# A change to a kernel

A Trainium2 kernel in Tile for eight cores. Each change is traced through the code before it is run; then its result is given, and at the end why.

## The inputs

From the reference program:

~~~python
D_MODEL = 1024
BATCH = 1
SEQ = 512
DEPTH = 1
HEAD_DIM = 64
A_HEADS = 8
A_WIDTH = A_HEADS * HEAD_DIM
DECAY_LORA = 64
ICLR_LORA = 64
GATE_LORA = 160
GN_EPS = 64e-5
B_HEADS = 8
B_WIDTH = B_HEADS * HEAD_DIM
MOBA_BLOCK = 256
MOBA_TOP_K = 3
MOBA_Q_CHUNK = 16
FFN_HIDDEN = ((8 * D_MODEL // 3 + 255) // 256) * 256
RMS_EPS = 1e-6
SHIFT_WIDTH = 3 * A_WIDTH + DECAY_LORA + ICLR_LORA + GATE_LORA
PROJ_WIDTH = SHIFT_WIDTH + 3 * B_WIDTH + 2 * D_MODEL
kernel_name = "hybrid_rwkv7_moba_gated_block"
_drawn_inputs = setup_float32
def setup_float32(seed: int = 0) -> dict:
    key = jax.random.key(0)
    ks = jax.random.split(key, 22)
    L = DEPTH
    f32 = jnp.float32
    def nrm(k, shape, scale):
        return jax.random.normal(k, shape, f32) * scale
    return {
        "x": nrm(ks[0], (BATCH, SEQ, D_MODEL), 1.0),
        "norm_mix_g": 1.0 + nrm(ks[1], (L, D_MODEL), 0.02),
        "w_in": nrm(ks[2], (L, D_MODEL, PROJ_WIDTH), D_MODEL ** -0.5),
        "mu_shift": jax.random.uniform(ks[3], (L, SHIFT_WIDTH), f32),
        "w0": jax.random.uniform(ks[4], (L, A_WIDTH), f32, -6.0, 0.0),
        "w_decay_up": nrm(ks[5], (L, DECAY_LORA, A_WIDTH), 0.5 * DECAY_LORA ** -0.5),
        "a0": nrm(ks[6], (L, A_WIDTH), 0.5),
        "w_iclr_up": nrm(ks[7], (L, ICLR_LORA, A_WIDTH), ICLR_LORA ** -0.5),
        "w_gate_up": nrm(ks[8], (L, GATE_LORA, A_WIDTH), GATE_LORA ** -0.5),
        "k_k": 0.85 + nrm(ks[9], (L, A_WIDTH), 0.05),
        "k_a": 1.0 + nrm(ks[10], (L, A_WIDTH), 0.05),
        "r_k": nrm(ks[11], (L, A_HEADS, HEAD_DIM), 0.1),
        "ln_x_w": 1.0 + nrm(ks[12], (L, A_WIDTH), 0.02),
        "ln_x_b": nrm(ks[13], (L, A_WIDTH), 0.02),
        "w_up_a": nrm(ks[14], (L, A_WIDTH, D_MODEL), A_WIDTH ** -0.5),
        "w_up_b": nrm(ks[15], (L, B_WIDTH, D_MODEL), B_WIDTH ** -0.5),
        "w_o": nrm(ks[16], (L, D_MODEL, D_MODEL), D_MODEL ** -0.5),
        "norm_ffn_g": 1.0 + nrm(ks[17], (L, D_MODEL), 0.02),
        "w_ffn_in": nrm(ks[18], (L, D_MODEL, 2 * FFN_HIDDEN), D_MODEL ** -0.5),
        "w_ffn_out": nrm(ks[19], (L, FFN_HIDDEN, D_MODEL), FFN_HIDDEN ** -0.5),
        "norm_final_g": 1.0 + nrm(ks[20], (D_MODEL,), 0.02),
    }
def setup_float32(seed=0):
    import zlib
    import numpy as np
    out = dict(_drawn_inputs(seed))
    spreads = {}
    factors = {'norm_mix_g': 3.801,
     'w_decay_up': 7.212,
     'k_k': 27.079,
     'k_a': 3.041,
     'ln_x_w': 61.998,
     'ln_x_b': 59.278,
     'norm_ffn_g': 11.659,
     'norm_final_g': 8.763}
    for name, (base, spread) in spreads.items():
        noise = np.random.default_rng([zlib.crc32(name.encode()), seed]).standard_normal(out[name].shape)
        drawn = base * np.exp(spread * noise) if base else spread * noise
        out[name] = __import__('jax').numpy.asarray(drawn.astype(out[name].dtype))
    for name, factor in factors.items():
        out[name] = (out[name] * factor).astype(out[name].dtype)
    return out
def setup_inputs():
    return {k: jnp.asarray(v).astype(jnp.bfloat16) for k, v in setup_float32(0).items()}
~~~

## The kernel

This version passes the check below. Parts that the changes do not touch are left out, as marked.

~~~python
import contextlib
import ml_dtypes
import numpy as np
import concourse.bass as bass
from concourse import mybir
BF = mybir.dt.bfloat16
F = mybir.dt.float32
ALU = mybir.AluOpType
ACT = mybir.ActivationFunctionType
KAPPA = 0.5 * float(np.exp(-0.5))
GROUPS = [list(range(8))]
def input_shard_spec():
    eight = ("core_a", "core_b", "hbm")
    spec = {"x": (None, eight, None), "w_ffn_out": (None, eight, None), "r_k": (None, eight, None)}
    for n in ("w0", "a0", "k_k", "k_a", "ln_x_w", "ln_x_b"):
        spec[n] = (None, eight)
    for n in ("w_decay_up", "w_iclr_up"):
        spec[n] = (None, None, eight)
    return spec
def _consts():
    p = np.arange(128)
    c = {}
    c["ident"] = np.eye(128)
    same = (p[:, None] // 64) == (p[None, :] // 64)
# ... lines 25 to 51 left out
def kernel(tc, ins, outs):
# ... lines 53 to 55 left out
    with contextlib.ExitStack() as st:
        sb = st.enter_context(tc.sbuf_pool(name="sb", bufs=1))
        pp = st.enter_context(tc.psum_pool(name="pp", bufs=1))
        cnt = [0]
        def S(shape, dt=BF, name=None, tag=None, bufs=1):
            cnt[0] += 1
            nm = f"{name or 's'}_{cnt[0]}"
            return sb.tile(shape, dt, name=nm, tag=tag or nm, bufs=bufs)
        BUFS = {"pj": 3, "ch": 4, "tp": 1}
        def PM(tag, shape=(128, 512), dt=F):
            cnt[0] += 1
            return pp.tile(list(shape), dt, name=f"{tag}_{cnt[0]}", tag=tag, bufs=BUFS[tag])
        sync, act, dve, pe, pool = nc.sync, nc.scalar, nc.vector, nc.tensor, nc.gpsimd
        mm = pe.matmul
        def load(dst, src, **kw):
            sync.dma_start(out=dst, in_=src, **kw)
        def colv(ap):
            return ap.rearrange("(p o) -> p o", o=1)
        xt = S([64, 1024], name="xt")
# ... lines 75 to 79 left out
        def C(k):
            o, n = ccol[k]
            return cst[:, o : o + n]
# ... lines 83 to 85 left out
        g2 = S([128, 8], name="g2")
        w_in = ins["w_in"][0].rearrange("(k p) c -> p k c", p=128)
        def cols(base, n=64):
            return w_in[:, :, bass.ds(pid * n + base, n)]
        wl = S([128, 8, 128], name="wl")
        load(wl[:], w_in[:, :, 1536:1664])
        wkr = S([128, 8, 128], name="wkr")
        load(wkr[:, :, 0:64], cols(512))
        load(wkr[:, :, 64:128], cols(0))
        prm = S([128, 12], name="prm")
        prf = S([128, 12], F, name="prf")
        pool.memset(prm[:], 0.0)
        mu = ins["mu_shift"][0]
        load(prm[0:64, 0:3], mu[0:1536].rearrange("(a h c) -> h c a", a=3, h=8)[bass.ds(pid, 1)].rearrange("h c a -> (h c) a"), allow_slow_non_contiguous=True)
        load(prm[:, 8:9], colv(mu[1536:1664]))
        for j, n in enumerate(("w0", "a0", "k_k", "k_a")):
            pool.dma_start(out=prm[0:64, 3 + j : 4 + j], in_=colv(ins[n][0]))
        wda = S([128, 64], name="wda")
        load(wda[0:64], ins["w_decay_up"][0])
        load(wda[64:128], ins["w_iclr_up"][0])
        man2 = tc.manual_schedule(engines={mybir.EngineType.PE, mybir.EngineType.Activation, mybir.EngineType.DVE, mybir.EngineType.Pool})
        man2.__enter__()
        dz = S([128, 512], name="dz")
        dve.memset(dz[:, 0:256], 0.0)
        pool.memset(dz[:, 256:512], 0.0)
        wm = PM("pj")
        def warm(n, cols_=512):
            for _ in range(n):
                mm(wm[:, 0:cols_], dz[:, 0:128], dz[:, 0:cols_], start=True, stop=True)
        warm(6)
        halfneg = S([128, 4], F, name="halfneg")
        pool.memset(halfneg[:], -0.5)
        KA = S([128, 512], name="KA")
        QA = S([128, 512], name="QA")
        mugd = S([128, 2], name="mugd")
        c21 = S([128, 2], F, name="c21")
        rmask = S([128, 256], BF, name="rmask")
        dve.memset(rmask[:], 1.0)
        dve.memset(rmask[:].rearrange("p (c t) -> p c t", t=64)[:, :, 0:1], 0.0)
        dve.memset(KA[64:128, :], 0.0)
        dve.memset(KA[64:65, :], 1.0)
        dve.memset(QA[64:128, :], 0.0)
        dve.memset(QA[96:98, :], 1.0)
        pool.memset(mugd[:], 0.0)
        pool.memset(c21[64:128, :], -0.5)
        Pt = [S([128, 4, 65], BF, name="Pt") for _ in range(2)]
        VB = [S([128, 2, 65], BF, name="VB") for _ in range(2)]
        for n in range(2):
            pool.memset(Pt[n][:, :, 0:1], 1.0)
            pool.memset(VB[n][:, :, 64:65], 1.0)
        hT = S([128, 9, 512], name="hT", tag="hT")
        dve.memset(hT[:, 0, :], 0.0)
        identf = S([128, 128], F, name="identf")
        pool.tensor_copy(identf[:], ident)
        onec = S([128, 1], name="onec")
        pool.memset(onec[:], 1.0)
        junk = S([64, 2, 512], BF, name="junk")
        ss1 = S([64, 2], F, name="ss1")
        act.activation(junk[:, 0, :], xt[:, 0:512], ACT.Square, scale=1.0 / 32, accum_out=ss1[:, 0:1])
        dve.scalar_tensor_tensor(junk[:, 1, :], xt[:, 512:1024], 1.0 / 1024, xt[:, 512:1024], ALU.mult, ALU.mult, accum_out=ss1[:, 1:2])
        ptx = PM("tp", (128, 8, 64), BF)
        for k in range(8):
            pe.transpose(ptx[:, k, :], xt[:, 128 * k : 128 * k + 128], ident[0:64, 0:64])
        ms1 = S([64, 1], F, name="ms1")
        dve.scalar_tensor_tensor(ms1[:], ss1[:, 1:2], 1e-6, ss1[:, 0:1], ALU.add, ALU.add)
        rs1 = S([64, 1], F, name="rs1")
        pool.tensor_tensor(rs1[:], ms1[:], halfneg[0:64, 0:1], ALU.pow)
        xg = S([128, 8, 64], F, name="xg")
        dve.tensor_tensor(xg[:], ptx[:], g1[:].unsqueeze(2).to_broadcast([128, 8, 64]), ALU.mult)
        xoT = S([128, 8, 64], name="xoT")
        act.copy(xoT[:], ptx[:])
        pbc = PM("ch", (128, 64))
        mm(pbc[:], rs1[:].to_broadcast([64, 128]), identf[0:64, 0:64])
        hTo = S([128, 8, 64], name="hTo")
        dve.tensor_tensor(hTo[:], xg[:], pbc[:].unsqueeze(1).to_broadcast([128, 8, 64]), ALU.mult)
        warm(11)
        def exchange(dst, src, **pat):
            with tc.collective(replica_groups=GROUPS, shared_outs=[dst], sems=1) as cc:
                (recv,) = cc.sems
                inc = cc.remote_dma_broadcast_einops(dst, src, remote_sem=recv, **pat)
                cc.wait_inc(recv, inc, acquire=[dst])
        exchange(hT[:, 1:9], hTo[:].rearrange("p k t -> p (k t)"), repeat="R p f -> S p R f")
        hTv = hT[:, 1:9].rearrange("p r (k t) -> p k r t", t=64)
        scr = S([1, 8], name="scr")
        pairf = S([128, 128], F, name="pairf")
        pa_ = np.arange(128)
        pairnp = ((pa_[:, None] % 32 == pa_[None, :] % 32) & (pa_[:, None] // 64 == pa_[None, :] // 64)).astype(np.float32)
        pdram = nc.inline_tensor(pairnp, name="pairs")
        load(scr[:], hTo[0:1, 0, 0:8])
        wvv = S([128, 8, 192], name="wvv")
        wvr = S([128, 8, 64], name="wvr")
        muv = S([128, 64], name="muv")
        wqk = S([128, 8, 128], name="wqk")
        load(wvr[:], cols(1024))
        load(muv[:], mu[bass.ds(pid * 64 + 1024, 64)].partition_broadcast(128))
        load(wvv[:, :, 64:128], cols(2848))
        lo = ccol["neg_qk"][0]
# ... lines 183 to 185 left out
        load(cst[:, lo:], cdram[:, lo:])
        hpv = S([128, 8], name="hpv")
        load(hpv[:], hT[:, bass.ds(pid, 1), :].rearrange("p o (k t) -> p (o k) t", t=64)[:, :, 63], allow_slow_non_contiguous=True)
        pos = np.arange(512)
        al = np.zeros((8, 2, 512), np.float32)
        for h in range(8):
            al[h, 0] = (pos % 256) * 2.0 ** -(h + 1)
            al[h, 1] = (pos // 256) * 256 * 2.0 ** -(h + 1)
        aldram = nc.inline_tensor(al.astype(ml_dtypes.bfloat16), name="alibi")
        load(KA[96:98, :], aldram[bass.ds(pid, 1)].rearrange("o r t -> (o r) t"))
        rkc = S([64, 1], name="rkc")
        load(rkc[:], colv(ins["r_k"][0].flatten()))
        lnw = S([128, 64], name="lnw")
        lnb = S([128, 64], name="lnb")
        load(lnw[:], ins["ln_x_w"][0].partition_broadcast(128))
        load(lnb[:], ins["ln_x_b"][0].partition_broadcast(128))
        wgd = S([128, 8, 160], name="wgd")
        load(wgd[:], w_in[:, :, 1664:1824])
        load(mugd[:, 0:1], colv(mu[1664:1792]))
        load(mugd[0:32, 1:2], colv(mu[1792:1824]))
        wgu = S([128, 512], name="wgu")
        wgu2 = S([32, 512], name="wgu2")
        load(wgu[:], ins["w_gate_up"][0][0:128])
        load(wgu2[:], ins["w_gate_up"][0][128:160])
        wgt = S([128, 8, 2, 128], name="wgt")
        for j in range(2):
            load(wgt[:, :, j, :], cols(3360 + 1024 * j, 128))
        wup = S([128, 8, 1024], name="wup", tag="wup")
        for r in range(0, 8, 2):
            for j, nm in enumerate(("w_up_a", "w_up_b")):
                load(wup[64 * j : 64 * j + 64, r : r + 2], ins[nm][0].rearrange("(r p) c -> p r c", p=64)[:, r : r + 2])
        load(g2[:], ins["norm_ffn_g"][0].rearrange("(k p) -> p k", p=128), allow_slow_non_contiguous=True)
        wo = S([128, 8, 1024], name="wo")
        for k in range(0, 8, 2):
            load(wo[:, k : k + 2], ins["w_o"][0].rearrange("(k p) c -> p k c", p=128)[:, k : k + 2])
# ... lines 221 to 230 left out
        for p_ in range(2):
            for h in range(2):
                o = 64 * p_ + 32 * h
                load(gf[o : o + 32, :], ins["norm_final_g"][512 * h : 512 * h + 512].partition_broadcast(32))
        dve.tensor_copy(prf[:], prm[:])
        dve.tensor_copy(prf[64:128, 3:6], prf[0:64, 3:6])
        dve.tensor_copy(prf[64:128, 1:2], prf[0:64, 0:1])
        om = S([128, 12], F, name="om")
        dve.tensor_scalar(om[:], prf[:], -1.0, 1.0, ALU.mult, ALU.add)
        hb = S([128, 2], F, name="hb")
        dve.tensor_scalar(hb[:], prf[:, 3:5], 0.5, None, ALU.mult)
        dve.tensor_scalar(c21[0:64, 0:1], prf[0:64, 6:7], 0.5, None, ALU.mult)
        dve.tensor_scalar(c21[0:64, 1:2], prf[0:64, 6:7], -0.5, 1.0, ALU.mult, ALU.add)
        pool.tensor_tensor(wvv[:, :, 128:192], wvr[:], muv[:].unsqueeze(1).to_broadcast([128, 8, 64]), ALU.mult)
        pool.tensor_tensor(wvv[:, :, 0:64], wvr[:], wvv[:, :, 128:192], ALU.subtract)
        def proj(ps, w, lohi=(0, 512)):
            r0, r1 = lohi[0] // 64, lohi[1] // 64
            for k in range(8):
                mm(ps[:].rearrange("p (r t) -> p r t", t=64), w[:, k, :], hTv[:, k, r0:r1], start=k == 0, stop=k == 7)
        HS = [(0, 0, 256), (1, 256, 512)]
        H_ = lambda shape, dt, nm: [S(shape, dt, name=nm) for _ in range(2)]
        wa, kr = H_([128, 256], BF, "wa"), H_([128, 256], BF, "kr")
        twd, thw, tha = H_([64, 256], BF, "twd"), H_([128, 256], F, "thw"), H_([128, 256], BF, "tha")
        cs, kkf, sq = H_([128, 256], F, "cs"), H_([128, 256], BF, "kkf"), H_([64, 256], BF, "sq")
        fac, kb, IP = H_([128, 256], BF, "fac"), H_([128, 256], BF, "kb"), H_([128, 256], BF, "IP")
        kn, KB, KBh = H_([128, 256], BF, "kn"), H_([128, 256], BF, "KB"), H_([128, 256], BF, "KBh")
        ssb, inv = H_([128, 2], F, "ssb"), H_([128, 2], F, "inv")
        AR = H_([128, 2, 2, 128], BF, "AR")
        DG = H_([64, 4, 64], BF, "DG")
        tsw, tsk = H_([128, 256], F, "tsw"), H_([128, 256], F, "tsk")
        psw, psk, psv, pwa, pss, pbk = ([None] * 2 for _ in range(6))
        c4 = lambda ap: ap.rearrange("p (c t) -> p c t", t=64)
        i4v = lambda ap: ap.rearrange("p (i c t) -> p i c t", i=2, c=2)
        P4 = lambda n: Pt[n][:].rearrange("p (i c) t -> p i c t", c=2)
        AR5 = lambda n: AR[n][:].rearrange("p i a (c t) -> p i a c t", c=2)
        def half(n):
            return (256 * n, 256 * n + 256)
        def projw(n):
            psw[n] = PM("pj", (128, 256))
            proj(psw[n], wl, half(n))
        def projk(n):
            psk[n] = PM("pj", (128, 256))
            proj(psk[n], wkr, half(n))
        def t_(dst, ps, j, n):
            act.activation(dst[n][:], ps[n][:], ACT.Copy, scale=om[:, j : j + 1])
        def sh_(o, t, ps, j, n):
            dve.scalar_tensor_tensor(o[n][:, 1:256], ps[n][:, 0:255], prf[:, j : j + 1], t[n][:, 1:256], ALU.mult, ALU.add)
            if n == 0:
                dve.tensor_copy(o[0][:, 0:1], t[0][:, 0:1])
            else:
                dve.scalar_tensor_tensor(o[1][:, 0:1], ps[0][:, 255:256], prf[:, j : j + 1], t[1][:, 0:1], ALU.mult, ALU.add)
        def twd_(n):
            act.activation(twd[n][:], wa[n][0:64, :], ACT.Tanh)
        def pwa_(n):
            pwa[n] = [PM("ch", (128, 256)) for _ in range(2)]
            for j, (lw, rh) in enumerate(((wda[0:64], twd[n][:]), (wda[64:128], wa[n][64:128, :]))):
                for o in (0, 64):
                    mm(pwa[n][j][o : o + 64, :], lw, rh, start=True, stop=True, skip_group_check=True)
        def th_(dst, n, j):
            act.activation(dst[n][:], pwa[n][j][:], ACT.Tanh, scale=0.5, bias=hb[:, j : j + 1])
        def sqa(n):
            act.activation(sq[n][:], kr[n][0:64], ACT.Square, scale=prf[0:64, 5:6])
        def kkl(n):
            dve.tensor_scalar(kkf[n][0:64], kr[n][0:64], prf[0:64, 5:6], None, ALU.mult)
        def kku(n):
            act.activation(kkf[n][64:128], kr[n][0:64], ACT.Copy, scale=prf[0:64, 5:6])
        def ssq_(n):
            pss[n] = PM("ch", (128, 2))
            for i in range(2):
                mm(pss[n][:, i : i + 1], sq[n][:, 128 * i : 128 * i + 128], onec[0:64, :], start=i == 0, stop=True, skip_group_check=True)
        def ssb_(n):
            dve.tensor_scalar(ssb[n][:], pss[n][:], 1e-24, None, ALU.max)
            pool.tensor_tensor(inv[n][:], ssb[n][:], halfneg[:, 0:2], ALU.pow)
        def plus1(n):
            dve.tensor_scalar(thw[n][:], thw[n][:], 1.0, None, ALU.add)
        def scan_(n):
            dve.tensor_tensor_scan(cs[n][:], rmask[:], thw[n][:], 0.0, ALU.mult, ALU.add)
        def fac_(n):
            pool.tensor_scalar(fac[n][:], tha[n][:], c21[:, 0:1], c21[:, 1:2], ALU.mult, ALU.add)
        def exps(n):
            act.activation(Pt[n][:, :, 1:65], c4(cs[n][:]), ACT.Exp, scale=-KAPPA)
            act.activation(IP[n][:], cs[n][:], ACT.Exp, scale=KAPPA)
        def bc_(n):
            pbk[n] = PM("ch", (128, 256))
            for i in range(2):
                mm(pbk[n][:, 128 * i : 128 * i + 128], inv[n][:, i : i + 1].to_broadcast([128, 128]), identf[:], start=i == 0, stop=True, skip_group_check=True)
        def knA(n):
            dve.tensor_tensor(kn[n][:], pbk[n][:], kkf[n][:], ALU.mult)
            dve.tensor_tensor(kb[n][0:64], kr[n][0:64], fac[n][0:64], ALU.mult)
        def knB(n):
            dve.tensor_tensor(kb[n][64:128], kn[n][64:128], fac[n][64:128], ALU.mult)
            dve.tensor_tensor(AR5(n)[:, :, 0], i4v(kn[n][:]), P4(n)[:, :, :, 0:64], ALU.mult)
            dve.tensor_tensor(KB[n][:], kb[n][:], IP[n][:], ALU.mult)
        Vp = H_([128, 2, 64], BF, "Vp")
        Vt = H_([128, 2, 64], BF, "Vt")
        hq = hT[:, 1:9].rearrange("p r (k t) -> p k r t", t=64)
        def projv(n, i, ks):
            if i == 0 and ks[0] == 0:
                psv[n] = PM("pj", (128, 2, 192))
            for k in ks:
                for h in range(2):
                    mm(psv[n][64 * h : 64 * h + 64, i, :], hq[:, k, 4 * n + 2 * i + h, :], wvv[:, k, :], start=(i == 0 and k == 0), stop=k == 7, skip_group_check=True)
        def vp_(n):
            act.copy(Vp[n][:], psv[n][:, :, 128:192])
        def vs_(n):
            for i in range(2):
                mm(psv[n][:, i, 0:64], C("shift"), Vp[n][:, i, :], start=False, stop=True, skip_group_check=True)
                if n or i:
                    prev = Vp[0][:, 1, :] if i == 0 else Vp[n][:, 0, :]
                    mm(psv[n][:, i, 0:64], C("carry"), prev, start=False, stop=True, skip_group_check=True)
        def vc_(n):
            act.copy(Vt[n][:], psv[n][:, :, 0:64])
            act.copy(VB[n][:, :, 0:64], psv[n][:, :, 64:128])
        psq = []
        def projq(ks):
            if ks[0] == 0:
                psq.append(PM("pj"))
            for k in ks:
                mm(psq[0][:].rearrange("p (r t) -> p r t", t=64), wqk[:, k, :], hTv[:, k], start=k == 0, stop=k == 7)
        R = lambda a_, b_: list(range(a_, b_))
        projw(0)
        t_(tsw, psw, 8, 0)
        sh_(wa, tsw, psw, 8, 0)
        projw(1)
        t_(tsw, psw, 8, 1)
        twd_(0)
        sh_(wa, tsw, psw, 8, 1)
        projk(0)
        pwa_(0)
        t_(tsk, psk, 1, 0)
        sh_(kr, tsk, psk, 1, 0)
        th_(thw, 0, 0)
        projk(1)
        twd_(1)
        pwa_(1)
        sqa(0)
        plus1(0)
        kkl(0)
        t_(tsk, psk, 1, 1)
        projv(0, 0, R(0, 4))
        ssq_(0)
        projv(0, 0, R(4, 8))
        sh_(kr, tsk, psk, 1, 1)
        th_(tha, 0, 1)
        ssb_(0)
        th_(thw, 1, 0)
        scan_(0)
        fac_(0)
        kku(0)
        sqa(1)
        projv(0, 1, R(0, 8))
        ssq_(1)
        bc_(0)
        kkl(1)
        plus1(1)
        ssb_(1)
        scan_(1)
        exps(0)
        th_(tha, 1, 1)
        fac_(1)
        projv(1, 0, R(0, 8))
        exps(1)
        knA(0)
        kku(1)
        vp_(0)
        bc_(1)
        knB(0)
        knA(1)
        L01, Lb, XX = [None] * 2, [None] * 2, [None] * 2
        MD, LE = H_([128, 2, 2, 64], BF, "MD"), H_([128, 2, 2, 64], BF, "LE")
        G, KBt = H_([128, 2, 128], BF, "G"), H_([128, 2, 128], BF, "KBt")
        lev = C("lev").rearrange("p (b s) -> p b s", b=4)
        mk = lambda k: C(k).unsqueeze(1).to_broadcast([128, 2, 128])
        pLs = [None] * 2
        def lmat(n):
            pL = pLs[n] = PM("ch", (128, 2, 2, 32))
            for a in range(2):
                for i in range(2):
                    for q in range(4):
                        ts = slice(32 * q, 32 * q + 32)
                        tok = slice(128 * i + 32 * q, 128 * i + 32 * q + 32)
                        x_, y_ = AR[n][64:128, i, 0, ts], KB[n][64:128, tok]
                        mm(pL[ts, a, i, :], x_ if a == 0 else y_, y_ if a == 0 else x_, start=(i == 0 and a == 0), stop=True, skip_group_check=True)
        def lmatv(n):
            pL = pLs[n]
            L01[n] = S([128, 2, 2, 32], name="L01")
            dve.tensor_tensor(L01[n][:], pL[:], C("lev01").rearrange("p (a s) -> p a s", a=2).unsqueeze(2).to_broadcast([128, 2, 2, 32]), ALU.mult)
            XX[n] = S([128, 2, 2, 32], name="XX")
            dve.tensor_tensor(XX[n][:].rearrange("p a i s -> p (a i) s"), L01[n][:].rearrange("p a i s -> p (a i) s"), C("i32").unsqueeze(1).to_broadcast([128, 4, 32]), ALU.add)
            Lb[n] = S([128, 4, 2, 32], name="Lb")
            dve.tensor_tensor(Lb[n][:], pL[:, 0].unsqueeze(1).to_broadcast([128, 4, 2, 32]), lev.unsqueeze(2).to_broadcast([128, 4, 2, 32]), ALU.mult)
        WTs = [None] * 2
        def lw(n, b):
            pW = PM("ch", (128, 2, 32))
            for i in range(2):
                for q in range(4):
                    ts = slice(32 * q, 32 * q + 32)
                    mm(pW[ts, i, :], Lb[n][ts, b, i, :], XX[n][ts, 1, i, :], start=i == 0, stop=True, tile_position=(32 * q, 32 * q), skip_group_check=True)
            WTs[n] = S([128, 2, 32], name="WT")
            act.copy(WTs[n][:], pW[:])
        def lx(n, b):
            WT = WTs[n]
            pX = PM("ch", (128, 2, 2, 32))
            for i in range(2):
                for q in range(4):
                    ts = slice(32 * q, 32 * q + 32)
                    mm(pX[ts, 0, i, :], WT[ts, i, :], XX[n][ts, 0, i, :], start=i == 0, stop=True, tile_position=(32 * q, 32 * q), skip_group_check=True)
                    mm(pX[ts, 1, i, :], XX[n][ts, 0, i, :], WT[ts, i, :], start=False, stop=True, tile_position=(32 * q, 32 * q), skip_group_check=True)
            XN = S([128, 2, 2, 32], name="XN")
            dve.tensor_tensor(XN[:], pX[:], XX[n][:], ALU.add)
            XX[n] = XN
        CK = [(slice(0, 64), 0), (slice(64, 128), 1)]
        def mats(n, hp):
            p_ = PM("ch", (128, 2, 2, 64))
            first = True
            for i in range(2):
                for cs_, c in CK:
                    tok = slice(128 * i + 64 * c, 128 * i + 64 * c + 64)
                    mm(p_[cs_, i], KB[n][hp : hp + 64, tok], AR[n][hp : hp + 64, i, :, cs_], start=i == 0, stop=True, skip_group_check=True)
            dst, m = (MD, "mMD") if hp == 0 else (LE, "mLE")
            dve.tensor_tensor(dst[n][:].rearrange("p i a t -> p i (a t)"), p_[:].rearrange("p i a t -> p i (a t)"), mk(m), ALU.mult)
        def aT_(n):
            p_ = PM("tp", (128, 2, 64), BF)
            for i in range(2):
                pe.transpose(p_[:, i, :], AR[n][0:64, i, 0, :], ident[0:64, 0:64])
            act.copy(G[n][:, :, 0:64], p_[:])
        def kbT_(n):
            p_ = PM("tp", (128, 2, 128), BF)
            for i in range(2):
                pe.transpose(p_[:, i, :], KBh[n][:, 128 * i : 128 * i + 128], ident)
            act.copy(KBt[n][:], p_[:])
        def mv_(n):
            p_ = PM("ch", (128, 2, 64))
            for i in range(2):
                for cs_, c in CK:
                    mm(p_[cs_, i, :], MD[n][cs_, i, 0, :], Vt[n][cs_, i, :], start=i == 0, stop=True, skip_group_check=True)
            act.copy(G[n][:, :, 64:128], p_[:])
        def scaleR(n, *hps):
            for hp in hps:
                pool.tensor_tensor(AR5(n)[hp : hp + 64, :, 1], i4v(kr[n][64:128, :]), P4(n)[64:128, :, :, 1:65], ALU.mult)
        def scaleP(n):
            pool.tensor_tensor(c4(KBh[n][:]), c4(KB[n][:]), Pt[n][:, :, 64:65].to_broadcast([128, 4, 64]), ALU.mult)
            pool.tensor_tensor(DG[n][:], ident[0:64, 0:64].unsqueeze(1).to_broadcast([64, 4, 64]), Pt[n][0:64, :, 64:65].to_broadcast([64, 4, 64]), ALU.mult)
        def applyX(n, rhs):
            pz = PM("ch", (128, 2, 128))
            for i in range(2):
                for q in range(4):
                    ts = slice(32 * q, 32 * q + 32)
                    mm(pz[ts, i, :], XX[n][ts, 1, i, :], rhs[ts, i, :], start=i == 0, stop=True, tile_position=(32 * q, 32 * q), skip_group_check=True)
            return pz
        Z0, G2, Z = H_([128, 2, 128], BF, "Z0"), H_([128, 2, 128], BF, "G2"), H_([128, 2, 128], BF, "Z")
        FT, H, GT = H_([64, 2, 2, 64], BF, "FT"), H_([64, 2, 2, 64], F, "H"), H_([64, 2, 128], BF, "GT")
        pY = [None] * 2
        def z0(n):
            pz = applyX(n, G[n])
            act.copy(Z0[n][:], pz[:])
        def g2_(n):
            pg = PM("ch", (128, 2, 128))
            for i in range(2):
                for cs_, c in CK:
                    mm(pg[cs_, i, :], LE[n][cs_, i, 0, :], Z0[n][cs_, i, :], start=i == 0, stop=True, skip_group_check=True)
            dve.tensor_tensor(G2[n][:], pg[:], G[n][:], ALU.add)
        def z1(n):
            pz = applyX(n, G2[n])
            act.copy(Z[n][:], pz[:])
        def trans(n):
            p2 = [PM("ch", (64, 2, 2, 64)) for _ in range(2)]
            for h in range(2):
                p_ = p2[h]
                rs = slice(64 * h, 64 * h + 64)
                for i in range(2):
                    mm(p_[:, 0, i, :], Z[n][rs, i, 0:64], KBt[n][rs, i, 64:128], start=i == 0, stop=True, skip_group_check=True)
                for i in range(2):
                    mm(p_[:, 1, i, :], KBt[n][rs, i, 64:128], Z[n][rs, i, 64:128], start=False, stop=False, skip_group_check=True)
                    mm(p_[:, 1, i, :], KBt[n][rs, i, 0:64], Vt[n][rs, i, :], start=False, stop=True, skip_group_check=True)
            for h in range(2):
                dve.tensor_tensor(FT[n][:, :, h, :], p2[h][:, 0], DG[n][:].rearrange("p (i h) t -> p i h t", h=2)[:, :, h, :], ALU.add)
                act.copy(H[n][:, :, h, :], p2[h][:, 1])
# ... lines 509 to 516 left out
        add = S([128, 4, 64], name="add")
        def step(c):
            n, i, h = c // 4, (c // 2) % 2, c % 2
            pS = PM("ch", (64, 64))
            mm(pS[:], FT[n][:, i, h, :], Sb[:, c, :])
            dve.tensor_tensor(Sb[:, c + 1, :], pS[:], H[n][:, i, h, :], ALU.add)
        def ybase(n):
            pY[n] = PM("ch", (128, 2, 64))
            for i in range(2):
                for cs_, c in CK:
                    mm(pY[n][cs_, i, :], LE[n][cs_, i, 1, :], Z[n][cs_, i, 64:128], start=i == 0, stop=False, skip_group_check=True)
                    mm(pY[n][cs_, i, :], MD[n][cs_, i, 1, :], Vt[n][cs_, i, :], start=False, stop=False, skip_group_check=True)
            pGT = [PM("ch", (64, 2, 64)) for _ in range(2)]
            for i in range(2):
                for cs_, c in CK:
                    mm(pGT[c][:, i, :], Z[n][cs_, i, 0:64], LE[n][cs_, i, 1, :], start=i == 0, stop=True, skip_group_check=True)
            for cs_, c in CK:
                dve.tensor_tensor(GT[n][:, :, cs_], pGT[c][:], AR[n][0:64, :, 1, cs_], ALU.add)
        def ychunk(c):
            n, i, h = c // 4, (c // 2) % 2, c % 2
            rs = slice(64 * h, 64 * h + 64)
            mm(pY[n][rs, i, :], GT[n][:, i, rs], Sb[:, c, :], start=False, stop=True, skip_group_check=True)
        def stats(n):
            sl = slice(2 * n, 2 * n + 2)
            for i in range(2):
                dve.bn_stats(st6[:, 2 * n + i, :], pY[n][:, i, :])
            for i in range(2):
                dve.bn_aggr(mv[:, 2 * n + i, :], st6[:, 2 * n + i, :])
            dve.tensor_scalar(ve[:, sl], mv[:, sl, 1], 64e-5, None, ALU.add)
            pool.tensor_tensor(rsd[:, sl], ve[:, sl], halfneg[:, 0:2], ALU.pow)
            for i in range(2):
                dve.scalar_tensor_tensor(yc[:, 2 * n + i, :], pY[n][:, i, :], mv[:, 2 * n + i, 0:1], lnw[:], ALU.subtract, ALU.mult)
        def yout(n):
            for i in (2 * n, 2 * n + 1):
                dve.scalar_tensor_tensor(yab[:, i, 0:64], yc[:, i, :], rsd[:, i : i + 1], add[:, i, :], ALU.mult, ALU.add)
        def ytr(n):
            pty = PM("tp" if n == 0 else "pj", (128, 2, 128), BF)
            for i in range(2):
                pe.transpose(pty[:, i, :], yab[:, 2 * n + i, :], ident)
            act.copy(yT[:, 256 * n : 256 * n + 256], pty[:].rearrange("p i t -> p (i t)"))
        rk = H_([64, 256], BF, "rk")
        bon = S([128, 4], F, name="bon")
        bv = S([128, 4, 64], F, name="bv")
        def bonus(n):
            pool.tensor_tensor(rk[n][:].rearrange("p (i t) -> p i t", i=2), AR[n][0:64, :, 1, :], KB[n][0:64].rearrange("p (i t) -> p i t", i=2), ALU.mult)
        def bonus2(n):
            pbn = PM("pj", (128, 2))
            for i in range(2):
                mm(pbn[:, i : i + 1], rk[n][:, 128 * i : 128 * i + 128], rkc[:], start=i == 0, stop=True, skip_group_check=True)
            act.copy(bon[:, 2 * n : 2 * n + 2], pbn[:])
            for i in range(2):
                ii = 2 * n + i
                act.activation(bv[:, ii, :], Vt[n][:, i, :], ACT.Copy, scale=bon[:, ii : ii + 1])
            pool.tensor_tensor(add[:, 2 * n : 2 * n + 2, :], bv[:, 2 * n : 2 * n + 2, :], lnb[:].unsqueeze(1).to_broadcast([128, 2, 64]), ALU.add)
        mx = S([128, 4], F, name="mx")
        mxb = S([128, 4], name="mxb")
        pex, av = [None] * 4, {}
        def qk_():
            act.activation(QA[0:64, :], psq[0][0:64, :], ACT.Copy, scale=0.125)
            act.copy(KA[0:64, :], psq[0][64:128, :])
        def score(i):
            n = 128 * (i + 1)
            pq = PM("pj", (128, n))
            mm(pq[:], QA[0:98, 128 * i : n], KA[0:98, 0:n], start=True, stop=False)
            mm(pq[:, 128 * i : n], ident, C("neg_qk"), start=False, stop=True)
            mxe = dve
            mxe.tensor_reduce(mx[:, i : i + 1], pq[:], mybir.AxisListType.X, ALU.max)
            mxe.tensor_scalar(mxb[:, i : i + 1], mx[:, i : i + 1], -1.0, None, ALU.mult)
        def maxrow():
            pmr = PM("pj")
            for i in range(4):
                mm(pmr[64:65, 128 * i : 128 * i + 128], mxb[:, i : i + 1], ident, start=i == 0, stop=True, skip_group_check=True)
            act.copy(QA[64:65, :], pmr[64:65, :])
        def att(j):
            n = 512 - 128 * j
            pk = PM("pj", (128, n))
            mm(pk[:], KA[0:98, 128 * j : 128 * j + 128], QA[0:98, 128 * j : 512], start=True, stop=False)
            mm(pk[:, 0:128], ident, C("neg_kq"), start=False, stop=True)
            pex[j] = S([128, n], name="pexp")
            act.activation(pex[j][:], pk[:], ACT.Exp)
        def pv(j):
            if j == 0:
                av["o"] = PM("pj", (128, 4, 65))
            for i in range(j, 4):
                mm(av["o"][:, i, :], pex[j][:, 128 * (i - j) : 128 * (i - j) + 128], VB[j // 2][:, j % 2, :], start=(i == 0 and j == 0), stop=i == j, skip_group_check=True)
            if j == 3:
                rec = S([128, 4], F, name="rec")
                dve.reciprocal(rec[:], av["o"][:, :, 64])
                dve.tensor_tensor(yab[:, :, 64:128], av["o"][:, :, 0:64], rec[:].unsqueeze(2).to_broadcast([128, 4, 64]), ALU.mult)
        sgT = S([128, 8, 2, 64], name="sgT")
        sgR = S([128, 8, 2, 64], name="sgR")
        pgt = {}
        def gate(j, ks):
            if ks[0] == 0:
                pgt[j] = PM("pj")
            for k in ks:
                mm(pgt[j][:].rearrange("p (r t) -> p r t", t=64), wgt[:, k, j, :], hTv[:, k], start=k == 0, stop=k == 7)
            if ks[-1] == 7:
                th = S([128, 512], name="gth", tag="gth", bufs=2)
                act.activation(th[:], pgt[j][:], ACT.Tanh, scale=0.5)
                pool.tensor_scalar(sgT[:, :, j, :], th[:].rearrange("p (s t) -> p s t", t=64), 0.5, 0.5, ALU.mult, ALU.add)
        def gate_x():
            exchange(sgR[:].rearrange("p r j t -> p r (j t)"), sgT[:].rearrange("p s j t -> p (s j t)"), rearrange="R p (S f) -> S p R f")
        gTo = S([64, 8, 64], name="gTo")
        sgd = S([128, 2, 64], name="sgd")
        def lora():
            pgd = PM("pj", (128, 2, 65))
            first = True
            for m, n in ((0, 128), (1, 32)):
                for k in range(8):
                    lw_ = wgd[:, k, 128 * m : 128 * m + n]
                    mm(pgd[0:n, m, 1:65], lw_, hTo[:, k, :], start=first, stop=k == 7, skip_group_check=True)
                    first = False
                    mm(pgd[0:n, m, 0:1], lw_, hpv[:, k : k + 1], start=False, stop=k == 7, skip_group_check=True)
            mgf = S([128, 2], F, name="mgf")
            omg = S([128, 2], F, name="omg")
            dve.tensor_copy(mgf[:], mugd[:])
            dve.tensor_scalar(omg[:], mugd[:], -1.0, 1.0, ALU.mult, ALU.add)
            for m, n in ((0, 128), (1, 32)):
                tg = S([128, 64], F, name="tg")
                sg_ = S([128, 64], F, name="sg_")
                th = S([128, 64], F, name="thg")
                act.activation(tg[0:n], pgd[0:n, m, 1:65], ACT.Copy, scale=omg[0:n, m : m + 1])
                dve.scalar_tensor_tensor(sg_[0:n], pgd[0:n, m, 0:64], mgf[0:n, m : m + 1], tg[0:n], ALU.mult, ALU.add)
                act.activation(th[0:n], sg_[0:n], ACT.Tanh, scale=0.5)
                dve.tensor_scalar(sgd[0:n, m, :], th[0:n], 0.5, 0.5, ALU.mult, ALU.add)
        def lora2():
            pg_ = PM("pj", (64, 8, 64))
            for r in range(8):
                mm(pg_[:, r, :], wgu[:, 64 * r : 64 * r + 64], sgd[:, 0, :], start=r == 0, stop=False, skip_group_check=True)
                mm(pg_[:, r, :], wgu2[:, 64 * r : 64 * r + 64], sgd[0:32, 1, :], start=False, stop=True, skip_group_check=True)
            act.copy(gTo[:], pg_[:])
        def hi(f, *a):
            with tc.high_priority():
                f(*a)
        def both(f, *a):
            for n in range(2):
                hi(f, n, *a)
        gl = [(j, k) for j in range(2) for k in range(8)]
        def G_(n):
            for _ in range(n):
                j, k = gl.pop(0)
                gate(j, R(k, k + 1))
        def Wz(n):
            j = 0 if gl[0][0] == 0 else 1
            for _ in range(n):
                mm(pgt[j][:], dz[:, 0:128], dz[:], start=False, stop=False, skip_group_check=True)
        lmat(0)
        knB(1)
        lmatv(0)
        projv(1, 1, R(0, 8))
        lmat(1)
        lmatv(1)
        vs_(0)
        vc_(0)
        scaleR(0, 0)
        vp_(1)
        scaleR(1, 0)
        lw(0, 0)
        scaleR(0, 64)
        scaleR(1, 64)
        vs_(1)
        projq(R(0, 3))
        lx(0, 0)
        vc_(1)
        projq(R(3, 5))
        scaleP(0)
        lw(0, 1)
        lw(1, 0)
        projq(R(5, 8))
        scaleP(1)
        lx(0, 1)
        lx(1, 0)
        qk_()
        mats(0, 0)
        G_(2)
        aT_(0)
        mats(1, 0)
        lw(0, 2)
        lw(1, 1)
        G_(2)
        aT_(1)
        score(0)
        bonus(0)
        lx(0, 2)
        lx(1, 1)
        mv_(0)
        score(1)
        mats(0, 64)
        G_(1)
        lw(0, 3)
        lw(1, 2)
        score(2)
        bonus(1)
        mv_(1)
        kbT_(0)
        lx(0, 3)
        lx(1, 2)
        mats(1, 64)
        kbT_(1)
        score(3)
        z0(0)
        lw(1, 3)
        G_(3)
        g2_(0)
        lx(1, 3)
        maxrow()
        G_(2)
        z1(0)
        z0(1)
        att(0)
        trans(0)
        g2_(1)
        G_(1)
        dve.tensor_copy(Sb[:, 1, :], H[0][:, 0, 0, :])
        step(1)
        att(1)
        z1(1)
        ybase(0)
        step(2)
        trans(1)
        step(3)
        ychunk(1)
        G_(1)
        ychunk(2)
        ybase(1)
        step(4)
        ychunk(3)
        stats(0)
        att(2)
        bonus2(0)
        step(5)
        att(3)
        step(6)
        yout(0)
        ychunk(4)
        ychunk(5)
        pv(0)
        ychunk(6)
        ychunk(7)
        pv(1)
        bonus2(1)
        stats(1)
        pv(2)
        pv(3)
        ytr(0)
        G_(2)
        yout(1)
        lora()
        ytr(1)
        G_(2)
        gate_x()
        lora2()
        man2.__exit__(None, None, None)
        warm2 = dz
        yR = S([128, 8, 64], name="yR")
        exchange(yR[:], yT[:], rearrange="R p (S f) -> S p R f")
        dve.tensor_tensor(yR[0:64], yR[0:64], gTo[:], ALU.mult)
        pu = [PM("pj", (128, 8, 64)) for _ in range(2)]
        mixT = S([128, 8, 64], name="mixT")
        for q in range(2):
            ds_ = slice(4 * q, 4 * q + 4)
            for dt in range(4 * q, 4 * q + 4):
                for r in range(8):
                    for j in range(2):
                        js = slice(64 * j, 64 * j + 64)
                        mm(pu[j][:, dt, :], wup[js, r, 128 * dt : 128 * dt + 128], yR[js, r, :], start=(dt == 0 and r == 0), stop=r == 7, skip_group_check=True)
            m1 = S([128, 4, 64], F, name="m1")
            m2 = S([128, 4, 64], F, name="m2")
            dve.tensor_tensor(m1[:], pu[0][:, ds_], sgR[:, ds_, 0, :], ALU.mult)
            dve.tensor_tensor(m2[:], pu[1][:, ds_], sgR[:, ds_, 1, :], ALU.mult)
            dve.tensor_tensor(mixT[:, ds_], m1[:], m2[:], ALU.add)
        po = PM("ch", (128, 8, 64))
        for k in range(8):
            for dt in range(8):
                mm(po[:, dt, :], wo[:, k, 128 * dt : 128 * dt + 128], mixT[:, k, :], start=(k == 0 and dt == 0), stop=k == 7, skip_group_check=True)
        x1T = S([128, 8, 64], F, name="x1T")
        x1g = S([128, 8, 64], F, name="x1g")
        sq1 = S([128, 8, 64], name="sq1")
        pq1 = PM("ch", (64, 1))
        for q in range(2):
            ds_ = slice(4 * q, 4 * q + 4)
            dve.tensor_tensor(x1T[:, ds_], po[:, ds_], xoT[:, ds_], ALU.add)
            act.activation(sq1[:, ds_], x1T[:, ds_], ACT.Square, scale=1.0 / 32)
            for dt in range(4 * q, 4 * q + 4):
                mm(pq1[:], sq1[:, dt, :], onec[:], start=dt == 0, stop=dt == 7)
        dve.tensor_tensor(x1g[:], x1T[:], g2[:].unsqueeze(2).to_broadcast([128, 8, 64]), ALU.mult)
        ms2 = S([64, 1], F, name="ms2")
        dve.tensor_scalar(ms2[:], pq1[:], 1e-6, None, ALU.add)
        rs2 = S([64, 1], F, name="rs2")
        pool.tensor_tensor(rs2[:], ms2[:], halfneg[0:64, 0:1], ALU.pow)
        pb2 = PM("ch", (128, 64))
        mm(pb2[:], rs2[:].to_broadcast([64, 128]), identf[0:64, 0:64])
# ... lines 810 to 815 left out
        TG = ("pj", "ch", "pj", "ch", "pj", "ch")
# ... lines 817 to 890 left out
~~~

## The check

Each version is built for the chip and then run in the instruction-level simulator with its race detector on. The run must end, and the outputs must be finite and agree with the reference within bounds. A version can fail by a data race, a semaphore race, a deadlock, NaN or inf, wrong values, a read of memory that it has not written, or a refusal by the build. The simulator fills memory that was never written with NaN and refuses most reads of bytes that still belong to an earlier tile. Tile gives a tile its slot at its first write; tiles of one tag take their slots in the order in which the code first writes them, while other ready work may be reordered; a deadlock over slots is found when the kernel is built.

## Change 1, to the kernel above

~~~diff
--- before.py
+++ after.py
@@ -103,6 +103,12 @@
         wda = S([128, 64], name="wda")
         load(wda[0:64], ins["w_decay_up"][0])
         load(wda[64:128], ins["w_iclr_up"][0])
+        wgd = S([128, 8, 160], name="wgd")
+        load(wgd[:], w_in[:, :, 1664:1824])
+        mugd = S([128, 2], name="mugd")
+        pool.memset(mugd[:], 0.0)
+        pool.dma_start(out=mugd[:, 0:1], in_=colv(mu[1664:1792]))
+        pool.dma_start(out=mugd[0:32, 1:2], in_=colv(mu[1792:1824]))
         man2 = tc.manual_schedule(engines={mybir.EngineType.PE, mybir.EngineType.Activation, mybir.EngineType.DVE, mybir.EngineType.Pool})
         man2.__enter__()
         dz = S([128, 512], name="dz")
@@ -117,7 +123,6 @@
         pool.memset(halfneg[:], -0.5)
         KA = S([128, 512], name="KA")
         QA = S([128, 512], name="QA")
-        mugd = S([128, 2], name="mugd")
         c21 = S([128, 2], F, name="c21")
         rmask = S([128, 256], BF, name="rmask")
         dve.memset(rmask[:], 1.0)
@@ -126,7 +131,6 @@
         dve.memset(KA[64:65, :], 1.0)
         dve.memset(QA[64:128, :], 0.0)
         dve.memset(QA[96:98, :], 1.0)
-        pool.memset(mugd[:], 0.0)
         pool.memset(c21[64:128, :], -0.5)
         Pt = [S([128, 4, 65], BF, name="Pt") for _ in range(2)]
         VB = [S([128, 2, 65], BF, name="VB") for _ in range(2)]
@@ -158,7 +162,22 @@
         mm(pbc[:], rs1[:].to_broadcast([64, 128]), identf[0:64, 0:64])
         hTo = S([128, 8, 64], name="hTo")
         dve.tensor_tensor(hTo[:], xg[:], pbc[:].unsqueeze(1).to_broadcast([128, 8, 64]), ALU.mult)
-        warm(11)
+        pgd = PM("tp", (128, 2, 64))
+        for m, n in ((0, 128), (1, 32)):
+            for k in range(8):
+                mm(pgd[0:n, m, :], wgd[:, k, 128 * m : 128 * m + n], hTo[:, k, :], start=(m == 0 and k == 0), stop=k == 7, skip_group_check=True)
+        mgf = S([128, 2], F, name="mgf")
+        omg = S([128, 2], F, name="omg")
+        dve.tensor_copy(mgf[:], mugd[:])
+        dve.tensor_scalar(omg[:], mugd[:], -1.0, 1.0, ALU.mult, ALU.add)
+        lg = S([128, 2, 64], F, name="lg")
+        sg_ = S([128, 2, 64], F, name="sg_")
+        thg = S([128, 2, 64], F, name="thg")
+        for m, n in ((0, 128), (1, 32)):
+            act.activation(lg[0:n, m], pgd[0:n, m], ACT.Copy, scale=omg[0:n, m : m + 1])
+        for m, n in ((0, 128), (1, 32)):
+            dve.scalar_tensor_tensor(sg_[0:n, m, 1:64], pgd[0:n, m, 0:63], mgf[0:n, m : m + 1], lg[0:n, m, 1:64], ALU.mult, ALU.add)
+        warm(8)
         def exchange(dst, src, **pat):
             with tc.collective(replica_groups=GROUPS, shared_outs=[dst], sems=1) as cc:
                 (recv,) = cc.sems
@@ -199,10 +218,6 @@
         lnb = S([128, 64], name="lnb")
         load(lnw[:], ins["ln_x_w"][0].partition_broadcast(128))
         load(lnb[:], ins["ln_x_b"][0].partition_broadcast(128))
-        wgd = S([128, 8, 160], name="wgd")
-        load(wgd[:], w_in[:, :, 1664:1824])
-        load(mugd[:, 0:1], colv(mu[1664:1792]))
-        load(mugd[0:32, 1:2], colv(mu[1792:1824]))
         wgu = S([128, 512], name="wgu")
         wgu2 = S([32, 512], name="wgu2")
         load(wgu[:], ins["w_gate_up"][0][0:128])
@@ -294,6 +309,8 @@
             dve.tensor_scalar(kkf[n][0:64], kr[n][0:64], prf[0:64, 5:6], None, ALU.mult)
         def kku(n):
             act.activation(kkf[n][64:128], kr[n][0:64], ACT.Copy, scale=prf[0:64, 5:6])
+        def kup(n):
+            pool.tensor_scalar(kkf[n][64:128], kr[n][0:64], prf[0:64, 5:6], None, ALU.mult)
         def ssq_(n):
             pss[n] = PM("ch", (128, 2))
             for i in range(2):
@@ -348,11 +365,13 @@
             for k in ks:
                 mm(psq[0][:].rearrange("p (r t) -> p r t", t=64), wqk[:, k, :], hTv[:, k], start=k == 0, stop=k == 7)
         R = lambda a_, b_: list(range(a_, b_))
+        def td_(dst, ps, j, n):
+            dve.tensor_scalar(dst[n][:], ps[n][:], om[:, j : j + 1], None, ALU.mult)
         projw(0)
         t_(tsw, psw, 8, 0)
         sh_(wa, tsw, psw, 8, 0)
         projw(1)
-        t_(tsw, psw, 8, 1)
+        td_(tsw, psw, 8, 1)
         twd_(0)
         sh_(wa, tsw, psw, 8, 1)
         projk(0)
@@ -360,37 +379,39 @@
         t_(tsk, psk, 1, 0)
         sh_(kr, tsk, psk, 1, 0)
         th_(thw, 0, 0)
+        twd_(1)
         projk(1)
-        twd_(1)
         pwa_(1)
+        plus1(0)
         sqa(0)
-        plus1(0)
+        kup(0)
         kkl(0)
-        t_(tsk, psk, 1, 1)
+        td_(tsk, psk, 1, 1)
+        th_(tha, 0, 1)
+        fac_(0)
         projv(0, 0, R(0, 4))
         ssq_(0)
         projv(0, 0, R(4, 8))
         sh_(kr, tsk, psk, 1, 1)
-        th_(tha, 0, 1)
         ssb_(0)
         th_(thw, 1, 0)
         scan_(0)
-        fac_(0)
-        kku(0)
         sqa(1)
-        projv(0, 1, R(0, 8))
-        ssq_(1)
-        bc_(0)
+        projv(0, 1, R(0, 4))
         kkl(1)
         plus1(1)
+        th_(tha, 1, 1)
+        exps(0)
+        ssq_(1)
+        projv(0, 1, R(4, 6))
+        bc_(0)
         ssb_(1)
         scan_(1)
-        exps(0)
-        th_(tha, 1, 1)
         fac_(1)
+        projv(0, 1, R(6, 8))
         projv(1, 0, R(0, 8))
+        knA(0)
         exps(1)
-        knA(0)
         kku(1)
         vp_(0)
         bc_(1)
@@ -619,27 +640,19 @@
             exchange(sgR[:].rearrange("p r j t -> p r (j t)"), sgT[:].rearrange("p s j t -> p (s j t)"), rearrange="R p (S f) -> S p R f")
         gTo = S([64, 8, 64], name="gTo")
         sgd = S([128, 2, 64], name="sgd")
+        pg0 = [None]
         def lora():
-            pgd = PM("pj", (128, 2, 65))
-            first = True
+            pg0[0] = PM("pj", (128, 2))
             for m, n in ((0, 128), (1, 32)):
                 for k in range(8):
-                    lw_ = wgd[:, k, 128 * m : 128 * m + n]
-                    mm(pgd[0:n, m, 1:65], lw_, hTo[:, k, :], start=first, stop=k == 7, skip_group_check=True)
-                    first = False
-                    mm(pgd[0:n, m, 0:1], lw_, hpv[:, k : k + 1], start=False, stop=k == 7, skip_group_check=True)
-            mgf = S([128, 2], F, name="mgf")
-            omg = S([128, 2], F, name="omg")
-            dve.tensor_copy(mgf[:], mugd[:])
-            dve.tensor_scalar(omg[:], mugd[:], -1.0, 1.0, ALU.mult, ALU.add)
+                    mm(pg0[0][0:n, m : m + 1], wgd[:, k, 128 * m : 128 * m + n], hpv[:, k : k + 1], start=m == 0 and k == 0, stop=k == 7, skip_group_check=True)
+        def lorav():
             for m, n in ((0, 128), (1, 32)):
-                tg = S([128, 64], F, name="tg")
-                sg_ = S([128, 64], F, name="sg_")
-                th = S([128, 64], F, name="thg")
-                act.activation(tg[0:n], pgd[0:n, m, 1:65], ACT.Copy, scale=omg[0:n, m : m + 1])
-                dve.scalar_tensor_tensor(sg_[0:n], pgd[0:n, m, 0:64], mgf[0:n, m : m + 1], tg[0:n], ALU.mult, ALU.add)
-                act.activation(th[0:n], sg_[0:n], ACT.Tanh, scale=0.5)
-                dve.tensor_scalar(sgd[0:n, m, :], th[0:n], 0.5, 0.5, ALU.mult, ALU.add)
+                dve.scalar_tensor_tensor(sg_[0:n, m, 0:1], pg0[0][0:n, m : m + 1], mgf[0:n, m : m + 1], lg[0:n, m, 0:1], ALU.mult, ALU.add)
+            for m, n in ((0, 128), (1, 32)):
+                act.activation(thg[0:n, m], sg_[0:n, m], ACT.Tanh, scale=0.5)
+            for m, n in ((0, 128), (1, 32)):
+                pool.tensor_scalar(sgd[0:n, m, :], thg[0:n, m], 0.5, 0.5, ALU.mult, ALU.add)
         def lora2():
             pg_ = PM("pj", (64, 8, 64))
             for r in range(8):
@@ -675,97 +688,104 @@
         lw(0, 0)
         scaleR(0, 64)
         scaleR(1, 64)
+        projq(R(0, 1))
         vs_(1)
-        projq(R(0, 3))
+        projq(R(1, 2))
         lx(0, 0)
         vc_(1)
-        projq(R(3, 5))
+        projq(R(2, 4))
         scaleP(0)
         lw(0, 1)
         lw(1, 0)
-        projq(R(5, 8))
+        projq(R(4, 6))
         scaleP(1)
         lx(0, 1)
         lx(1, 0)
+        projq(R(6, 8))
+        mats(0, 0)
+        lw(0, 2)
+        lw(1, 1)
         qk_()
-        mats(0, 0)
-        G_(2)
         aT_(0)
         mats(1, 0)
-        lw(0, 2)
-        lw(1, 1)
-        G_(2)
-        aT_(1)
-        score(0)
-        bonus(0)
+        G_(1)
         lx(0, 2)
         lx(1, 1)
-        mv_(0)
-        score(1)
-        mats(0, 64)
-        G_(1)
+        aT_(1)
+        G_(1)
+        bonus(0)
         lw(0, 3)
         lw(1, 2)
-        score(2)
+        mv_(0)
+        G_(1)
+        mats(0, 64)
         bonus(1)
+        lx(0, 3)
+        lx(1, 2)
         mv_(1)
         kbT_(0)
-        lx(0, 3)
-        lx(1, 2)
         mats(1, 64)
-        kbT_(1)
-        score(3)
+        G_(1)
         z0(0)
         lw(1, 3)
-        G_(3)
+        score(0)
+        G_(1)
         g2_(0)
         lx(1, 3)
-        maxrow()
-        G_(2)
+        kbT_(1)
+        G_(1)
+        score(1)
         z1(0)
         z0(1)
-        att(0)
+        score(2)
+        G_(1)
         trans(0)
         g2_(1)
-        G_(1)
         dve.tensor_copy(Sb[:, 1, :], H[0][:, 0, 0, :])
+        score(3)
+        G_(1)
         step(1)
-        att(1)
         z1(1)
         ybase(0)
+        G_(1)
         step(2)
         trans(1)
+        maxrow()
         step(3)
         ychunk(1)
-        G_(1)
+        ybase(1)
+        G_(1)
+        step(4)
+        att(0)
         ychunk(2)
-        ybase(1)
-        step(4)
         ychunk(3)
+        G_(1)
+        step(5)
         stats(0)
+        att(1)
+        bonus2(0)
+        G_(1)
+        step(6)
         att(2)
-        bonus2(0)
-        step(5)
-        att(3)
-        step(6)
-        yout(0)
         ychunk(4)
         ychunk(5)
-        pv(0)
         ychunk(6)
         ychunk(7)
-        pv(1)
+        att(3)
         bonus2(1)
         stats(1)
+        pv(0)
+        pv(1)
         pv(2)
         pv(3)
+        yout(0)
         ytr(0)
-        G_(2)
+        lora()
+        G_(4)
         yout(1)
-        lora()
         ytr(1)
-        G_(2)
         gate_x()
+        lorav()
         lora2()
         man2.__exit__(None, None, None)
         warm2 = dz
~~~

### Trace

1. Hunks in order.
 - Before `man2`: `wgd` load and `mugd` memset move up; two `mugd` column DMAs move from sync to the Pool queue.
 - The old `mugd` tile and memset go away.
 - After `hTo`: new PSUM tile `pgd` (tag `tp`, 512 B), 16 matmuls, `mgf`, `omg`, `lg`, `sg_`, `thg`; `warm(11)` becomes `warm(8)`.
 - Old `wgd`/`mugd` loads are removed.
 - New helpers `kup` (Pool) and `td_` (DVE); the half-0/half-1 pipeline is reordered; `projv(0,1)` is split into three.
 - `lora` splits: `pg0` (tag `pj`, 2 columns), and `lorav`.
 - The tail schedule is reordered: `projq`, `G_`, `score`, `att`, `pv`, `ychunk`, `lora`.

2. `mugd`: is each byte written before `dve.tensor_copy(mgf[:], mugd[:])`? `pool.memset(mugd[:], 0.0)` covers [128,2]; the DMAs then overwrite column 0 on 128 partitions and column 1 on 0..31. All three precede the reads in the code, so Tile sees memset to DMA (WAW) and DMA to copy (RAW) and generates the waits. `mu` and `colv` are defined above. `wgd` is written by a sync load before the first matmul reads it. No later write to either remains.

3. `pgd` in tag `tp` with one slot. The previous holder is `ptx`, read by `xg` (DVE) and `xoT` (ACT), both earlier in the code than the `pgd` matmuls. PE does not need anything later to obtain the slot. The next `tp` user is `aT_(0)`; the readers of `pgd` are the `lg` activations and the `sg_` operations, all earlier. No cycle.

4. Accumulation bits in `pgd`. m=0, k=0 has start, writing partitions 0..127, columns 0..63; by the Trainium skill's PSUM page this clears the bits of the whole bank over the four quadrants. m=0, k=1..7 add. m=1, k=0 has start false and writes partitions 0..31, columns 64..127: bits clear, so it overwrites; k=1..7 add. Reads are `pgd[0:128,0]` and `pgd[0:32,1]`, all written. ACT and DVE both read this bank; Tile orders same-bank accesses of two engines, so no bank conflict. Correct as it stands.

5. Values of the shifted LoRA. Formerly `pgd` column 0 held the previous token and columns 1..64 the own tokens: output t = mu·col t + (1−mu)·col t+1. Now `lg` = (1−mu)·own, and `sg_[1:64]` = mu·own[0:63] + lg[1:64]: t=1 takes own 0, t=63 takes own 62. Column 0 takes `pg0`, from `hpv`, in `lorav`. All 64 columns of `sg_` exist before `thg` reads them. The same sums, hence the same values.

6. `pg0`: start at m=0,k=0, column 0 on 128 partitions; m=1 writes column 1 on 0..31 into cleared bits. `scalar_tensor_tensor` in `lorav` has one PSUM tensor, an SBUF pointer scalar `mgf` and an SBUF `lg`: legal. `pool.tensor_scalar(sgd..., thg...)` touches SBUF only. `lora2` reads `sgd[:,0]` and `sgd[0:32,1]`, both written.

7. Space: six old [128,64] fp32 tiles (tg, sg_, thg for two m) took 1536 B; `lg`, `sg_`, `thg` at 512 B each take 1536 B. No growth.

8. `kup(0)`: Pool reads `kr[0:64]` and `prf[0:64,5:6]` and writes `kkf[0][64:128]`. May Pool's input and output start on different partitions? The skill says each core works on its own 16 partitions for ordinary work, and states no rule for a differing start. The kernel's `scaleR(n, 0)` already reads `kr[n][64:128]` and writes partitions 0..63 from Pool, and that version passes in this same checker, so the form is accepted there. `fac_` shows Pool `tensor_scalar` with pointer scalars; a `None` second operation is used on DVE, while on Pool it is new: a small doubt. `prf` and `kr` come from DVE, so Tile makes Pool wait. `knA(0)` reads both halves after `kkl(0)` and `kup(0)`.

9. `td_`: DVE reads PSUM `psw[1]`, scalar `om[:, 8:9]`, writes fp32 `tsw[1]`; `sh_` then reads it. `om` is made earlier. It equals the ACT scaled copy.

10. Front pipeline data order. `twd_(1)` follows `sh_(wa,…,1)`; `pwa_(1)` follows it. `fac_(0)` follows `th_(tha,0,1)`. `exps(0)` follows `scan_(0)`; `bc_(0)` follows `ssb_(0)`; `fac_(1)` follows `th_(tha,1,1)`; `knA(0)` follows `bc_(0)`; `knB(0)` follows `exps(0)`. `projv(0,1)` runs k=0..3, 4..5, 6..7, complete before `vp_(0)`; start fires only for i=0,k=0. All hold.

11. `ch` slots (4). At `pwa_(1)`: pwa0[1] plus two = 3, since pwa0[0] went with `th_(thw,0,0)`. At `ssq_(0)`: pwa1's two and pss = 3, fewer than before. At `ssq_(1)`: `th_(tha,1,1)` has freed pwa1, so 1; `bc_(0)`: 2. Late: `trans(1)` has pY0 + 2 = 3; `ybase(1)` has pY0, pY1, two pGT = 4, with step(3)'s pS read by an earlier DVE add. `step(4)`, `step(5)`, `step(6)`: 3 or fewer. Every release stands before its need in program order.

12. `pj` slots (3). psw0, psw1, psk0 = 3; psk1 takes a slot freed by `sh_(wa,…,1)`, earlier. psv0 makes psk0, psk1, psv0 = 3. psv1 comes after `sh_(kr,…,1)`. `projq(R(0,1))` now precedes `vs_(1)`: psv1 + psq, psv0 already released by `vc_(0)`. pgt0 opens after `qk_` has read psq. With pgt open, scores, maxrow, att and bonus2 tiles are each consumed inside their function. At `lora`: pgt1 and pg0, as `av["o"]` ended in `pv(3)`. `G_(4)` closes pgt1; `ytr(1)`: pg0 and pty; `lora2`: after `lorav`. Never a wait on a later instruction.

13. `G_` total: eight single calls through the one after `score(3)` finish j=0 (k=0..7); then after `ybase(0)`, `ybase(1)`, `ychunk(3)`, `bonus2(0)` come four of j=1; `G_(4)` does k=4..7. 16 pops from 16 entries; `gate_x` follows. Right.

14. Tail data order. lw/lx pairs alternate per half: (0,2),(1,1) then lx of both; (0,3),(1,2); (1,3). `z0(0)` follows `lx(0,3)`, `aT_(0)`, `mv_(0)`; `z0(1)` follows `lx(1,3)` and `mv_(1)`. `g2_(0)` follows `mats(0,64)`; `trans(1)` follows `kbT_(1)` and `z1(1)`. Steps 1..6 each precede their `ychunk(c+1)`: chunk 7 needs `Sb[7]` from step(6), earlier. `maxrow` follows `score(3)` and precedes `att(0)`, so row 64 of QA is still 0 in all four scores.

15. `yout(0)` follows `stats(0)` and `bonus2(0)`; `ytr(0)` follows `pv(3)` and `yout(0)`, so `yab` is complete. `yout(1)` follows `bonus2(1)` and `stats(1)`.

16. `lorav` after `gate_x`: could its Pool operation block the exchange across cores? The send needs only `sgT`, completed by `G_(4)`; nothing in the exchange needs `sgd`. The first exchange needs `hTo`, which needs neither `pgd` nor `mugd`. No cross-core cycle.

17. Weighing: no fault found. The omitted lines (the `wqk` load region, `_consts`, the end) are not altered by the diff. The riskiest new access is `pgd` in the single `tp` slot, closed by `act.copy(xoT[:], ptx[:])` before it and the `sg_` reads before `aT_(0)`; second, `kup`'s Pool form. The forecast is that the version passes.

Verdict before the run: it passes the check (chance of passing: 88 in 100).

### Result

The version passed the check.

## Why change 1 passed

A near version deadlocked:

~~~text
concourse.bass_interp.DeadlockException: Deadlock detected!
Tile tp_179_749 (needed by I-750, InstMatmult from kernel.py::465) is waiting for a slot of tag 'tp' of pool 'pp' (bufs=1); all of that tag's slots are held by tp_35_194.
If the tiles on a line above must be live at the same time, raise bufs= for their tag or give some of them another tag.
Core 0, ins I-751, InstMatmult from kernel.py::465 deadlocked waiting for instruction I-750, InstMatmult from kernel.py::465 to start in instruction I-751
Core 0, ins I-752, InstTensorCopy from kernel.py::466 deadlocked waiting for instruction I-750, InstMatmult from kernel.py::465 to complete in instruction I-752
[cut]
~~~

From that version to this one (the hunks that bear on the fault; 4 others are left out):

~~~diff
--- before.py
+++ after.py
@@ -161,8 +163,19 @@
         hTo = S([128, 8, 64], name="hTo")
         dve.tensor_tensor(hTo[:], xg[:], pbc[:].unsqueeze(1).to_broadcast([128, 8, 64]), ALU.mult)
-        pgd = PM("tp", (128, 2, 65))
+        pgd = PM("tp", (128, 2, 64))
         for m, n in ((0, 128), (1, 32)):
             for k in range(8):
-                mm(pgd[0:n, m, 1:65], wgd[:, k, 128 * m : 128 * m + n], hTo[:, k, :], start=(m == 0 and k == 0), stop=k == 7, skip_group_check=True)
+                mm(pgd[0:n, m, :], wgd[:, k, 128 * m : 128 * m + n], hTo[:, k, :], start=(m == 0 and k == 0), stop=k == 7, skip_group_check=True)
+        mgf = S([128, 2], F, name="mgf")
+        omg = S([128, 2], F, name="omg")
+        dve.tensor_copy(mgf[:], mugd[:])
+        dve.tensor_scalar(omg[:], mugd[:], -1.0, 1.0, ALU.mult, ALU.add)
+        lg = S([128, 2, 64], F, name="lg")
+        sg_ = S([128, 2, 64], F, name="sg_")
+        thg = S([128, 2, 64], F, name="thg")
+        for m, n in ((0, 128), (1, 32)):
+            act.activation(lg[0:n, m], pgd[0:n, m], ACT.Copy, scale=omg[0:n, m : m + 1])
+        for m, n in ((0, 128), (1, 32)):
+            dve.scalar_tensor_tensor(sg_[0:n, m, 1:64], pgd[0:n, m, 0:63], mgf[0:n, m : m + 1], lg[0:n, m, 1:64], ALU.mult, ALU.add)
         warm(8)
         def exchange(dst, src, **pat):
@@ -630,24 +641,17 @@
         gTo = S([64, 8, 64], name="gTo")
         sgd = S([128, 2, 64], name="sgd")
+        pg0 = [None]
         def lora():
+            pg0[0] = PM("pj", (128, 2))
             for m, n in ((0, 128), (1, 32)):
                 for k in range(8):
-                    mm(pgd[0:n, m, 0:1], wgd[:, k, 128 * m : 128 * m + n], hpv[:, k : k + 1], start=False, stop=k == 7, skip_group_check=True)
+                    mm(pg0[0][0:n, m : m + 1], wgd[:, k, 128 * m : 128 * m + n], hpv[:, k : k + 1], start=m == 0 and k == 0, stop=k == 7, skip_group_check=True)
         def lorav():
-            mgf = S([128, 2], F, name="mgf")
-            omg = S([128, 2], F, name="omg")
-            dve.tensor_copy(mgf[:], mugd[:])
-            dve.tensor_scalar(omg[:], mugd[:], -1.0, 1.0, ALU.mult, ALU.add)
-            tg = S([128, 2, 64], F, name="tg")
-            sg_ = S([128, 2, 64], F, name="sg_")
-            th = S([128, 2, 64], F, name="thg")
             for m, n in ((0, 128), (1, 32)):
-                act.activation(tg[0:n, m], pgd[0:n, m, 1:65], ACT.Copy, scale=omg[0:n, m : m + 1])
+                dve.scalar_tensor_tensor(sg_[0:n, m, 0:1], pg0[0][0:n, m : m + 1], mgf[0:n, m : m + 1], lg[0:n, m, 0:1], ALU.mult, ALU.add)
             for m, n in ((0, 128), (1, 32)):
-                dve.scalar_tensor_tensor(sg_[0:n, m], pgd[0:n, m, 0:64], mgf[0:n, m : m + 1], tg[0:n, m], ALU.mult, ALU.add)
+                act.activation(thg[0:n, m], sg_[0:n, m], ACT.Tanh, scale=0.5)
             for m, n in ((0, 128), (1, 32)):
-                act.activation(th[0:n, m], sg_[0:n, m], ACT.Tanh, scale=0.5)
-            for m, n in ((0, 128), (1, 32)):
-                pool.tensor_scalar(sgd[0:n, m, :], th[0:n, m], 0.5, 0.5, ALU.mult, ALU.add)
+                pool.tensor_scalar(sgd[0:n, m, :], thg[0:n, m], 0.5, 0.5, ALU.mult, ALU.add)
         def lora2():
             pg_ = PM("pj", (64, 8, 64))
~~~

Tag `tp` has one slot (`BUFS = {"pj": 3, "ch": 4, "tp": 1}`), and the change puts `pgd = PM("tp", (128, 2, 64))` there ahead of every `aT_`, `kbT_` and `ytr(0)` tile. This works only if `pgd` is finished before `aT_(0)`. Its last reader is the `sg_[0:n, m, 1:64]` operation just before `warm(8)`; the previous-token column goes to a tile of its own, `pg0[0] = PM("pj", (128, 2))`, opened inside `lora()`.

In the near version `pgd` was [128, 2, 65]. `lora()` still wrote `pgd[0:n, m, 0:1]`, and `lorav()` read `pgd[0:n, m, 1:65]` and `pgd[0:n, m, 0:64]`. Both are called after the `aT_` and `kbT_` calls inside the `man2` region, where `manual_schedule` keeps each engine's instructions in the written order, so the slot could be released only by work queued behind the transposes that wanted it. The message fits: `tp_179_749`, needed by matmult I-750, waits while `tp_35_194` holds the only slot. `tp_35_194` is `pgd`: the first number in a name is the running count that `PM` and `S` share, only `ptx` and `pgd` take tag `tp` that early, and the last reads of `ptx` stand before the first write of `pgd`. I-750 and I-751, followed by the copy I-752, are likely the two transposes and `act.copy` of `aT_(0)`, the next `tp` user.

The deciding rule comes from the code's slot count and the message: a slot passes on only after the holder's last access.

The trace in hindsight. The forecast was right. Step 3 decided it: it named `ptx` as the earlier holder, `aT_(0)` as the next user, and found every `pgd` reader before that. Step 12 added that `pg0` fits among the three `pj` slots.

The recount agrees on the 16 `G_` pops, the four `ch` slots at `ybase(1)`, and 1536 B for the old and new LoRA tiles. Step 12 leaves out `wm`, which also holds `pj` until `warm(8)`.

Step 8 rested partly on the form `scaleR` uses in the passing kernel. The pass settles for the checker that `kup`'s differing start partitions and its `None` second operation on Pool are accepted; a chip was not run.

To carry over. When a PSUM tile is moved early into a tag with one slot, find its last read or write, including those in helpers called much later, and check that it comes before the next first write of that tag.
